# A change to a kernel

A Trainium2 kernel in Tile for eight cores. Each change is traced through the code before it is run; then its result is given, and at the end why.

## The inputs

From the reference program:

~~~python
D_MODEL = 1024
BATCH = 1
SEQ = 256
DEPTH = 2
HEAD_DIM = 64
MOBA_HEADS = D_MODEL // (2 * HEAD_DIM)
NSA_HEADS = D_MODEL // (2 * HEAD_DIM)
NSA_KV_GROUPS = 2
NSA_HPG = NSA_HEADS // NSA_KV_GROUPS
MOBA_BLOCK = 256
MOBA_TOPK = 3
CMP_LEN = 32
CMP_STRIDE = 16
SLC_BLOCK = 64
SLC_TOPN = 16
WINDOW = 512
Q_CHUNK = 128
RMS_EPS = 1e-6
NEG = -1e9
FORCE_BONUS = 1e4
MOBA_W = MOBA_HEADS * HEAD_DIM
NSA_W = NSA_HEADS * HEAD_DIM
KV_W = NSA_KV_GROUPS * HEAD_DIM
SPLITS = [MOBA_W] * 4 + [NSA_W] + [KV_W] * 6 + [3 * NSA_HEADS] + [NSA_W]
D_IN = sum(SPLITS)
kernel_name = "hybrid_moba_nsa_sandwich_adaln"
_drawn_inputs = setup_float32
def setup_float32(seed: int = 0) -> dict:
    key = jax.random.key(0)
    ks = jax.random.split(key, 16)
    L, D, dh = DEPTH, D_MODEL, HEAD_DIM
    nrm = lambda k, shape, s: jax.random.normal(k, shape, jnp.float32) * s
    return {
        "x": nrm(ks[0], (BATCH, SEQ, D), 1.0),
        "c": nrm(ks[1], (BATCH, D), 1.0),
        "w_ada": nrm(ks[2], (L, D, 3 * D), D ** -0.5),
        "b_ada": nrm(ks[3], (L, 3 * D), 0.01),
        "g_pre": 1.0 + nrm(ks[4], (L, D), 0.1),
        "g_post": 1.0 + nrm(ks[5], (L, D), 0.1),
        "w_in": nrm(ks[6], (L, D, D_IN), D ** -0.5),
        "w_out": nrm(ks[7], (L, D, D), D ** -0.5),
        "pe_k": nrm(ks[8], (L, CMP_LEN, dh), 0.1),
        "pe_v": nrm(ks[9], (L, CMP_LEN, dh), 0.1),
        "w_ck1": nrm(ks[10], (L, CMP_LEN * dh, dh), (CMP_LEN * dh) ** -0.5),
        "w_ck2": nrm(ks[11], (L, dh, dh), dh ** -0.5),
        "w_cv1": nrm(ks[12], (L, CMP_LEN * dh, dh), (CMP_LEN * dh) ** -0.5),
        "w_cv2": nrm(ks[13], (L, dh, dh), dh ** -0.5),
    }
def setup_float32(seed=0):
    import zlib
    import numpy as np
    out = dict(_drawn_inputs(seed))
    spreads = {}
    factors = {'b_ada': 3.149, 'pe_k': 8.0}
    for name, (base, spread) in spreads.items():
        noise = np.random.default_rng([zlib.crc32(name.encode()), seed]).standard_normal(out[name].shape)
        drawn = base * np.exp(spread * noise) if base else spread * noise
        out[name] = __import__('jax').numpy.asarray(drawn.astype(out[name].dtype))
    for name, factor in factors.items():
        out[name] = (out[name] * factor).astype(out[name].dtype)
    return out
def setup_inputs():
    return {k: jnp.asarray(v).astype(jnp.bfloat16) for k, v in setup_float32(0).items()}
~~~

## The kernel

This version passes the check below.

~~~python
import numpy as np
import ml_dtypes
from concourse import mybir, bass
BF = mybir.dt.bfloat16
F32 = mybir.dt.float32
ACT = mybir.ActivationFunctionType
OP = mybir.AluOpType
AX = mybir.AxisListType
NEG = -float(2 ** 30)
EPS = 1e-6
C_B = 0
C_BC = 384
C_SEL = 416
C_GM = 544
C_X = 546
TBW = 610
def input_shard_spec():
    return {
        "w_ada": (None, None, ("core_a", "core_b", "hbm")),
        "b_ada": (None, ("core_a", "core_b", "hbm")),
    }
def _tables():
    ta = np.zeros((128, 256), np.float32)
    p = np.arange(128)
    ta[p, p] = 1.0
    ta[:, 128:256] = (p[:, None] % 32 == p[None, :] % 32)
    tb = np.zeros((8, 128, TBW), np.float32)
    pos = np.arange(256)
    for c in range(8):
        sl = 2.0 ** (-(c + 1))
        t = tb[c]
        q0, q1 = pos[:128], pos[128:]
        def bias(q, k):
            return np.where(q[:, None] >= k[None, :], sl * k[None, :], NEG)
        t[:, 0:128] = bias(q0, q0)
        t[:, 128:384] = bias(q1, pos)
        kp = 16 * np.arange(15) + 31
        cb = np.full((256, 16), NEG)
        cb[:, :15] = np.where(pos[:, None] >= kp[None, :], sl * kp[None, :], NEG)
        cb[:31, 15] = 0.0
        t[:, C_BC:C_BC + 16] = cb[:128]
        t[:, C_BC + 16:C_BC + 32] = cb[128:]
        g = c // 4
        for d in range(64):
            t[d, C_SEL + 64 * g + d] = 1.0
        t[:, C_GM + g] = 0.125
        for u in range(32):
            tok = 32 * c + u
            t[tok % 128, C_X + 32 * (tok // 128) + u] = 1.0
    return ta.astype(ml_dtypes.bfloat16), tb.astype(ml_dtypes.bfloat16)
def kernel(tc, ins, outs):
    nc = tc.nc
    ta_np, tb_np = _tables()
    ta_d = nc.inline_tensor(ta_np, name="tab_a")
    tb_d = nc.inline_tensor(tb_np, name="tab_b")
    pid = nc.sync.partition_id()
    pid_g = nc.gpsimd.partition_id()
    V, S, P, G = nc.vector, nc.scalar, nc.tensor, nc.gpsimd
    SYNC = mybir.DependencyInfo(mybir.DependencyClass.Sync, mybir.DependencyReason.DATA)
    def nm_of(i):
        return (getattr(i, "ins", None) or i).name
    def gate(dma, after):
        tc.add_manual_dep(getattr(dma, "ins", None) or dma, nm_of(after), SYNC, reason="pace the loads")
    with tc.sbuf_pool(name="sbuf", bufs=1) as sb, tc.psum_pool(name="ps", bufs=1) as pp, tc.manual_schedule():
        def T(shape, dt, name):
            return sb.tile(shape, dt, name=name)
        def PS(name):
            return pp.tile([128, 512], F32, name="bank" + name)
        def PSB(name):
            return pp.tile([128, 512], F32, name="bank" + name)[:].bitcast(BF)
        ct = T([128, 8], BF, "ct")
        tabA = T([128, 256], BF, "tabA")
        tabB = T([128, TBW], BF, "tabB")
        wada = [T([128, 8, 384], BF, f"wada{l}") for l in range(2)]
        xr = T([128, 2, 1024], BF, "xr")
        rows = T([38, 128], BF, "rows")
        rowp = T([4, 2, 128], BF, "rowp")
        WKV = [T([128, 8, 99], BF, f"wkv{l}") for l in range(2)]
        WQ = [T([128, 8, 128], BF, f"wq{l}") for l in range(2)]
        WV = [T([128, 8, 128], BF, f"wv{l}") for l in range(2)]
        WZ = [T([128, 8, 128], BF, f"wz{l}") for l in range(2)]
        WC1 = [T([32, 2, 2, 4, 64], BF, f"wc1{l}") for l in range(2)]
        WC2 = [T([128, 64], BF, f"wc2{l}") for l in range(2)]
        WO = [T([128, 8, 1024], BF, f"wo{l}") for l in range(2)]
        gates = {}
        ones = T([128, 512], BF, "ones")
        V.memset(ones[:], 1.0)
        dum = T([128, 1], F32, "dum")
        S.activation(dum[:], ones[:, 0:1], ACT.Exp)
        A = nc.scalar.dma_start
        A(out=tabA[:], in_=ta_d[:, :])
        D = nc.sync.dma_start
        D(out=ct[:], in_=ins["c"][0].rearrange("(p k) -> p k", p=128))
        for a in range(2):
            D(out=xr[:, a, :], in_=ins["x"][0, 128 * a:128 * a + 128, :])
        wa = [ins["w_ada"][l].rearrange("(p k) c -> p k c", p=128) for l in range(2)]
        def ld_ada(l, h):
            return D(out=wada[l][:, 4 * h:4 * h + 4, :], in_=wa[l][:, 4 * h:4 * h + 4, :])
        ld_ada(0, 0)
        ld_ada(0, 1)
        def ld_small():
            for v, nm in enumerate(("pe_k", "pe_v")):
                src = ins[nm].rearrange("l (a i) d -> i (l a) d", a=2)[bass.ds(pid * 2, 2)]
                D(out=rowp[:, :, 64 * v:64 * v + 64], in_=src.rearrange("j q d -> q j d"))
        def seg(l, dst, base, width, k0=0, k1=8):
            wi = ins["w_in"][l].rearrange("(k p) c -> p k c", p=128)
            return D(out=dst[:, k0:k1, :], in_=wi[:, k0:k1, bass.ds(pid * width + base, width)])
        def ld_kv(l):
            seg(l, WKV[l][:, :, 64:96], 2560, 32)
            seg(l, WKV[l][:, :, 0:64], 2816, 64)
            seg(l, WKV[l][:, :, 96:99], 3328, 3)
        def ld_qk(l):
            return seg(l, WQ[l][:, :, 0:64], 0, 64), seg(l, WQ[l][:, :, 64:128], 512, 64)
        def ld_vq(l):
            return seg(l, WV[l][:, :, 0:64], 1024, 64), seg(l, WV[l][:, :, 64:128], 2048, 64)
        def ld_z(l):
            return seg(l, WZ[l][:, :, 0:64], 1536, 64), seg(l, WZ[l][:, :, 64:128], 3352, 64)
        def ld_c1(l, q=D, pd=pid):
            for v, nm in enumerate(("w_ck1", "w_cv1")):
                src = ins[nm][l].rearrange("(a r) e -> r a e", a=2)[bass.ds(pd * 128, 128)].rearrange("(x d) a e -> d a x e", d=32)
                for a in range(2):
                    q(out=WC1[l][:, v, a, :, :], in_=src[:, a])
        def ld_c2(l):
            D(out=WC2[l][0:64, :], in_=ins["w_ck2"][l])
            D(out=WC2[l][64:128, :], in_=ins["w_cv2"][l])
        def ld_o(l, q):
            i, hh = q // 2, q % 2
            src = ins["w_out"][l, 512 * hh + 256 * i:512 * hh + 256 * i + 256, :].rearrange("(k p) c -> p k c", p=64)
            return D(out=WO[l][64 * hh:64 * hh + 64, 4 * i:4 * i + 4, :], in_=src)
        def ld_tab():
            return D(out=tabB[:], in_=tb_d[bass.ds(pid, 1), :, :].rearrange("a p f -> p (a f)"))
        mhalf = T([128, 2], F32, "mhalf")
        G.memset(mhalf[:], -0.5)
        epsr = T([128, 4], F32, "epsr")
        G.memset(epsr[:], 0.0)
        G.memset(epsr[:, 0:1], EPS)
        G.memset(epsr[:, 3:4], EPS)
        Vm = [T([128, 2, 64], BF, f"vm{l}") for l in range(2)]
        Vn = [T([128, 4, 64], BF, f"vn{l}") for l in range(2)]
        Vc = [T([16, 64], BF, f"vc{l}") for l in range(2)]
        kcm = [T([64, 16], BF, f"kcm{l}") for l in range(2)]
        for l in range(2):
            G.memset(Vc[l][:], 0.0)
            G.memset(kcm[l][:], 0.0)
        ld_c1(0, nc.gpsimd.dma_start, pid_g)
        idb = tabA[:, 0:128]
        btf = T([128, 128], F32, "btf")
        gm = T([64, 2], F32, "gm")
        mod_l = [T([128, 3], F32, f"modl{l}") for l in range(2)]
        mod_e = [T([128, 8, 3], F32, f"mode{l}") for l in range(2)]
        kc_l = [T([32, 8, 32], BF, f"kcl{l}") for l in range(2)]
        kc_e = [T([32, 8, 32], BF, f"kce{l}") for l in range(2)]
        kv_l = [T([64, 256], BF, f"kvl{l}") for l in range(2)]
        kv_e = [T([64, 8, 256], BF, f"kve{l}") for l in range(2)]
        hid_l = [T([128, 8, 15], BF, f"hidl{l}") for l in range(2)]
        hid_e = [T([128, 8, 15], BF, f"hide{l}") for l in range(2)]
        yT_l = [T([128, 8, 32], BF, f"ytl{l}") for l in range(2)]
        yT_e = [T([128, 8, 32], BF, f"yte{l}") for l in range(2)]
        hT0 = T([128, 8, 256], BF, "hT0")
        h_l = [T([128, 4, 32], BF, f"hl{i}") for i in range(2)]
        h_e = [T([128, 8, 4, 32], BF, f"he{i}") for i in range(2)]
        xo_l = T([128, 256], BF, "xol")
        xo_e = T([128, 8, 256], BF, "xoe")
        def warm(n, bank="F"):
            if n:
                w = PS(bank)
                for _ in range(n):
                    P.matmul(w[:, 0:512], ones[:, 0:128], ones[:], start=True, stop=True)
        shared = [t[:] for t in (*mod_e, *kc_e, *kv_e, *hid_e, *yT_e, *h_e, xo_e)]
        nsem = len(shared) + 3
        with tc.collective(replica_groups=[list(range(8))], shared_outs=shared, sems=nsem) as cc:
            sems = list(cc.sems)
            def ag(dst, src, pat="R p f -> S p R f"):
                sem = sems.pop(0)
                n = cc.remote_dma_broadcast_einops(dst, src, remote_sem=sem, repeat=pat)
                cc.wait_inc(sem, n, acquire=[dst])
            def a2a(dst, src, pat="R p S f -> S p R f"):
                sem = sems.pop(0)
                n = cc.remote_dma_broadcast_einops(dst, src, remote_sem=sem, rearrange=pat)
                cc.wait_inc(sem, n, acquire=[dst])
            ld_kv(0)
            ld_small()
            warm(9, "H")
            cs = T([128, 8], BF, "cs")
            cth = T([128, 8], F32, "cth")
            S.activation(cth[:], ct[:], ACT.Tanh, scale=0.5)
            A(out=rows[32:38, :], in_=ins["b_ada"].rearrange("l (k p) -> (l k) p", p=128))
            A(out=rows[0:16, :], in_=ins["g_pre"].rearrange("l (k p) -> (l k) p", p=128))
            A(out=rows[16:32, :], in_=ins["g_post"].rearrange("l (k p) -> (l k) p", p=128))
            V.scalar_tensor_tensor(cth[:], cth[:], 1.0, ct[:], OP.add, OP.mult)
            V.tensor_scalar(cs[:], cth[:], 0.5, None, OP.mult)
            rT = T([128, 38], F32, "rT")
            rTb = T([32, 32], BF, "rTb")
            a_t = [T([128, 8], F32, f"a{l}") for l in range(2)]
            s_t = [None, None]
            gg = [T([128, 256], F32, f"gg{l}") for l in range(2)]
            gc = [T([128, 8], F32, f"gc{l}") for l in range(2)]
            gb = [T([128, 2, 4, 32], BF, f"gb{l}") for l in range(2)]
            mod_ps = {}
            def mod_mm(l, bank, h):
                if h == 0:
                    mod_ps[l] = PS(bank)
                for m in range(3):
                    for k in range(4 * h, 4 * h + 4):
                        gates[f"mm{l}{h}{m}"] = P.matmul(mod_ps[l][:, m:m + 1], wada[l][:, k, 128 * m:128 * m + 128], cs[:, k:k + 1], start=(k == 0 and m == 0), stop=(k == 7), skip_group_check=True)
            def mod_add(l):
                V.tensor_tensor(mod_l[l][:], mod_ps[l][:, 0:3], rT[:, 32 + 3 * l:35 + 3 * l], OP.add)
            def mod_as(l):
                e = mod_e[l][:].rearrange("p r m -> p (r m)")
                V.scalar_tensor_tensor(a_t[l][:], e[:, 8:16], 1.0, rT[:, 8 * l:8 * l + 8], OP.add, OP.mult)
                s_t[l] = e[:, 0:8]
            def mod_gb(l):
                e = mod_e[l][:].rearrange("p r m -> p (r m)")
                G.tensor_tensor(gc[l][:], e[:, 16:24], rT[:, 16 + 8 * l:24 + 8 * l], OP.mult)
                G.tensor_copy(gb[l][:], gc[l][:].rearrange("p (j h) -> p h j", h=2).unsqueeze(3).to_broadcast([128, 2, 4, 32]))
            def mod_gg(l, bank):
                ps = PS(bank)
                for hh in range(2):
                    P.matmul(ps[:, 128 * hh:128 * hh + 128], gb[l][:, hh, :, :].rearrange("p j t -> p (j t)"), idb, start=True, stop=True)
                return lambda: S.copy(gg[l][:], ps[:, 0:256])
            junk = T([128, 1024], BF, "junk")
            junk1 = T([128, 1024], BF, "junk1")
            junk2 = T([128, 256], F32, "junk2")
            ss0 = T([128, 2], F32, "ss0")
            r0v = T([128, 2], F32, "r0v")
            r0 = T([128, 2], F32, "r0")
            xn = T([128, 2, 1024], BF, "xn")
            xT = T([128, 8, 256], BF, "xT")
            V.scalar_tensor_tensor(junk1[:], xr[:, 0, :], 1.0, xr[:, 0, :], OP.mult, OP.mult, accum_out=ss0[:, 0:1])
            S.activation(junk[:], xr[:, 1, :], ACT.Square, accum_out=ss0[:, 1:2])
            for tt in range(2):
                V.tensor_scalar(r0v[:, tt:tt + 1], ss0[:, tt:tt + 1], 1.0 / 1024, EPS, OP.mult, OP.add)
                G.tensor_tensor(r0[:, tt:tt + 1], r0v[:, tt:tt + 1], mhalf[:, 0:1], OP.pow)
            G.tensor_scalar(btf[:], tabA[:, 128:256], 1.0 / 1024, None, OP.mult)
            for tt in range(2):
                V.tensor_scalar(xn[:, tt, :], xr[:, tt, :], r0[:, tt:tt + 1], None, OP.mult)
            warm(3, "H")
            tb = [PSB("F"), PSB("E"), PSB("G")]
            def x_T(tt):
                for k in range(8):
                    b, o = (tt, k) if tt == 0 else (1 + k // 4, k % 4)
                    P.transpose(tb[b][:, 128 * o:128 * o + 128], xn[:, tt, 128 * k:128 * k + 128], idb)
            mod_mm(0, "A", 0)
            x_T(0)
            ps_r = PSB("B")
            P.transpose(ps_r[:, 0:38], rows[:], idb[0:38, 0:38])
            mod_mm(0, "A", 1)
            x_T(1)
            V.tensor_copy(rT[:], ps_r[:, 0:38])
            S.copy(xT[:, :, 0:128], tb[0][:].rearrange("p (k t) -> p k t", k=8))
            mod_add(0)
            ag(mod_e[0][:], mod_l[0][:])
            gate(ld_qk(0)[0], gates["mm011"])
            seg(0, WV[0][:, :, 64:128], 2048, 64)
            seg(0, WV[0][:, :, 0:64], 1024, 64)
            ld_tab()
            ld_c2(0)
            V.tensor_copy(xT[:, 0:4, 128:256], tb[1][:, 0:512].rearrange("p (k t) -> p k t", k=4))
            S.copy(xT[:, 4:8, 128:256], tb[2][:, 0:512].rearrange("p (k t) -> p k t", k=4))
            warm(6, "H")
            mod_as(0)
            for k in range(8):
                if k in (1, 5):
                    S.activation(hT0[:, k, :], xT[:, k, :], ACT.Identity, bias=s_t[0][:, k:k + 1], scale=a_t[0][:, k:k + 1])
                elif k in (3, 7):
                    G.tensor_scalar(hT0[:, k, :], xT[:, k, :], a_t[0][:, k:k + 1], s_t[0][:, k:k + 1], OP.mult, OP.add)
                else:
                    V.tensor_scalar(hT0[:, k, :], xT[:, k, :], a_t[0][:, k:k + 1], s_t[0][:, k:k + 1], OP.mult, OP.add)
            xcur = T([128, 256], F32, "xcur0")
            h4_ = [T([128, 4, 15], F32, f"h4{l}") for l in range(2)]
            junk3 = T([128, 256], F32, "junk3")
            hb = [T([128, 1], F32, f"hb{l}") for l in range(2)]
            def mk_pe(bank):
                ps = PS(bank)
                for vh in range(4):
                    for j in range(2):
                        P.matmul(ps[0:32, 8 * vh + 4 * j:8 * vh + 4 * j + 4], rowp[:, j, 32 * vh:32 * vh + 32], idb[0:4, 0:4], start=True, stop=True)
                V.tensor_copy(rTb[:], ps[0:32, 0:32])
            def mk_hb(l, bank):
                ps = PS(bank)
                for v in range(2):
                    for x in range(8):
                        o = 16 * v + 8 * (x % 2) + 4 * ((x // 2) % 2) + 2 * l + x // 4
                        P.matmul(ps[64 * v:64 * v + 64, 0:1], WC1[l][:, v, x // 4, x % 4, :], rTb[:, o:o + 1], start=(x == 0), stop=(x == 7))
                V.tensor_copy(hb[l][:], ps[:, 0:1])
            for l in range(2):
                KO = list(range(8)) if l == 0 else [0, 2, 4, 6, 1, 3, 5, 7]
                hT = [(hT0[:, k, :] if l == 0 else h_e[k % 2][:, :, k // 2, :]) for k in range(8)]
                def proj(ps, W, lo, hi, p0=0, k0=0, k1=8):
                    for ki in range(k0, k1):
                        k = KO[ki]
                        mm = P.matmul(ps[p0:p0 + hi - lo, 0:256], W[:, k, lo:hi], hT[k], start=(ki == 0), stop=(ki == 7))
                    return mm
                ps_kv, ps_kc = PS("A"), PS("D")
                for k in KO:
                    P.matmul(ps_kv[0:64, 0:256], WKV[l][:, k, 0:64], hT[k], start=(k == KO[0]), stop=(k == KO[7]))
                    P.matmul(ps_kc[64:99, 0:256], WKV[l][:, k, 64:99], hT[k], start=(k == KO[0]), stop=(k == KO[7]))
                gates[f"kc{l}"] = V.tensor_copy(kc_l[l][:].rearrange("p s (i j) -> p s i j", j=2), ps_kc[64:96, 0:256].rearrange("p (i s j) -> p s i j", s=8, j=2))
                gates[f"kv{l}"] = S.copy(kv_l[l][:], ps_kv[0:64, 0:256])
                a2a(kc_e[l][:], kc_l[l][:])
                ag(kv_e[l][:], kv_l[l][:])
                if l == 0:
                    mod_gb(0)
                kv = kv_e[l]
                gate(ld_z(l)[0], gates[f"kc{l}"])
                ps_q, ps_k = PS("B"), PS("C")
                for k in KO:
                    P.matmul(ps_q[0:64, 0:256], WQ[l][:, k, 0:64], hT[k], start=(k == KO[0]), stop=(k == KO[7]))
                    P.matmul(ps_k[64:128, 0:256], WQ[l][:, k, 64:128], hT[k], start=(k == KO[0]), stop=(k == KO[7]))
                Qm = T([64, 256], BF, f"qm{l}")
                Km = T([64, 256], BF, f"km{l}")
                Qg = T([64, 2, 256], BF, f"qg{l}")
                vmT = T([64, 256], BF, f"vmt{l}")
                gT = T([3, 256], BF, f"gT{l}")
                S.copy(gT[:], ps_kc[96:99, 0:256])
                V.tensor_scalar(Qm[:], ps_q[0:64, 0:256], 0.125, None, OP.mult)
                S.copy(Km[:], ps_k[64:128, 0:256])
                if l == 0:
                    mk_pe("F")
                ps_v = PS("E")
                proj(ps_v, WV[l], 0, 128)
                if l == 0:
                    mk_hb(0, "F")
                if l == 0:
                    S.copy(gm[:], tabB[0:64, C_GM:C_GM + 2])
                def new_mx(nm):
                    return T([128, 2], F32, f"mx{nm}{l}"), T([128, 2], F32, f"sm{nm}{l}"), T([128, 2], F32, f"rc{nm}{l}")
                def st_bias(b):
                    s = PS(b)
                    P.matmul(s[:, 0:384], idb, tabB[:, C_B:C_B + 384], start=True, stop=False, skip_group_check=True)
                    return s
                def st_S(s, qk):
                    for i, (q, k) in enumerate(qk):
                        last = i == len(qk) - 1
                        P.matmul(s[:, 0:128], q[:, 0:128], k[:, 0:128], start=False, stop=last, skip_group_check=True)
                        P.matmul(s[:, 128:384], q[:, 128:256], k[:, 0:256], start=False, stop=last, skip_group_check=True)
                def st_max(s, mx, tt):
                    V.reduce_max(mx[0][:, tt:tt + 1], s[:, 128 * tt:128 + 256 * tt], AX.X, negate=True)
                def st_exp(s, mx, p, tt):
                    S.activation(p[:, 128 * tt:128 + 256 * tt], s[:, 128 * tt:128 + 256 * tt], ACT.Exp, bias=mx[0][:, tt:tt + 1], accum_out=mx[1][:, tt:tt + 1])
                def st_rec(mx, g=None):
                    V.reciprocal(mx[2][:], mx[1][:])
                    if g is not None:
                        V.tensor_tensor(mx[2][:], mx[2][:], g, OP.mult)
                def st_scale(mx, p, eng=V):
                    for tt in range(2):
                        ps = p[:, 128 * tt:128 + 256 * tt]
                        eng.tensor_scalar(ps, ps, mx[2][:, tt:tt + 1], None, OP.mult)
                def new_p(nm):
                    return T([128, 384], BF, f"p{nm}{l}"), T([128, 384], BF, f"pt{nm}{l}")
                def st_T(b, p):
                    t = PSB(b)
                    for i in range(3):
                        P.transpose(t[:, 128 * i:128 * i + 128], p[:, 128 * i:128 * i + 128], idb)
                    return t
                def st_PV(o, pt, v0, v1, first, last):
                    P.matmul(o[:, 0:256], v0, pt[:, 0:256], start=first, stop=False, skip_group_check=True)
                    P.matmul(o[:, 128:256], v1, pt[:, 256:384], start=False, stop=last, skip_group_check=True)
                mx_m, mx_0, mx_1, mx_c = new_mx("m"), new_mx("n0"), new_mx("n1"), new_mx("c")
                (p_m, pt_m), (p_0, pt_0), (p_1, pt_1) = new_p("m"), new_p("n0"), new_p("n1")
                ps_h = PS("B")
                kcv = kc_e[l][:].rearrange("p (v g h) (i j) -> p v g h i j", v=2, g=2, j=2)
                for v in range(2):
                    for x in range(8):
                        a, jj, h = x // 4, (x // 2) % 2, x % 2
                        gates[f"hm{l}"] = P.matmul(ps_h[64 * v:64 * v + 64, 0:30], WC1[l][:, v, a, x % 4, :], kcv[:, v, :, h, a:a + 15, jj], start=(x == 0), stop=(x == 7))
                s_m = st_bias("G")
                st_S(s_m, [(Qm, Km)])
                S.activation(Qg[:, 0, :], ps_v[64:128, 0:256], ACT.Copy, scale=gm[:, 0:1])
                gates[f"hid{l}"] = S.activation(
                    hid_l[l][:].rearrange("p (g r) t -> p g r t", g=2),
                    ps_h[:, 0:30].rearrange("p (g t) -> p g t", g=2).unsqueeze(2).to_broadcast([128, 2, 4, 15]),
                    ACT.Identity, bias=hb[l][:])
                a2a(hid_e[l][:], hid_l[l][:])
                S.activation(Qg[:, 1, :], ps_v[64:128, 0:256], ACT.Copy, scale=gm[:, 1:2])
                st_max(s_m, mx_m, 0)
                st_max(s_m, mx_m, 1)
                V.tensor_copy(vmT[:], ps_v[0:64, 0:256])
                for i in range(4):
                    r = ld_o(l, i)
                    if i == 0:
                        gate(r, gates[f"hm{l}"])
                s_0 = st_bias("H")
                s_1 = st_bias("D")
                st_exp(s_m, mx_m, p_m, 0)
                st_exp(s_m, mx_m, p_m, 1)
                Kn = lambda q: [(Qg[:, g, :], kv[:, 2 * q + g, :]) for g in range(2)]
                st_S(s_0, Kn(0))
                st_S(s_1, Kn(2))
                st_max(s_0, mx_0, 0)
                st_max(s_0, mx_0, 1)
                ps_t = PSB("C")
                for tt in range(2):
                    P.transpose(ps_t[:, 64 * tt:64 * tt + 64], vmT[:, 128 * tt:128 * tt + 128], idb[0:64, 0:64])
                st_max(s_1, mx_1, 0)
                st_max(s_1, mx_1, 1)
                ps_g = PS("A")
                for tt in range(2):
                    P.matmul(ps_g[:, 256 + 3 * tt:259 + 3 * tt], gT[:, 128 * tt:128 * tt + 128], idb[0:3, 0:3], start=True, stop=True)
                for b in range(2):
                    for tt in range(2):
                        for g in range(2):
                            P.matmul(ps_g[:, 128 * b + 64 * tt:128 * b + 64 * tt + 64], kv[:, 2 + 4 * b + g, 128 * tt:128 * tt + 128], tabB[0:64, C_SEL + 64 * g:C_SEL + 64 * g + 64], start=(g == 0), stop=(g == 1))
                st_exp(s_0, mx_0, p_0, 0)
                gt = T([128, 2, 3], F32, f"gt{l}")
                S.activation(gt[:], ps_g[:, 256:262].rearrange("p (t j) -> p t j", t=2), ACT.Tanh, scale=0.5)
                st_exp(s_0, mx_0, p_0, 1)
                st_exp(s_1, mx_1, p_1, 0)
                ps_z = PS("E")
                proj(ps_z, WZ[l], 0, 128)
                hx = T([128, 15], F32, f"hx{l}")
                h2 = T([128, 15], F32, f"h2{l}")
                hg = T([128, 15], BF, f"hg{l}")
                h4 = T([128, 4, 15], F32, f"h4{l}")
                G.tensor_tensor(h4[:], hid_e[l][:, 0:4, :], hid_e[l][:, 4:8, :], OP.add)
                G.tensor_tensor(h4[:, 0:2, :], h4[:, 0:2, :], h4[:, 2:4, :], OP.add)
                G.tensor_tensor(hx[:], h4[:, 0, :], h4[:, 1, :], OP.add)
                G.tensor_tensor(h2[:], hx[:], hx[:], OP.mult)
                G.tensor_scalar(h2[:], h2[:], 0.044715, 1.0, OP.mult, OP.add)
                G.tensor_tensor(h2[:], h2[:], hx[:], OP.mult)
                V.tensor_scalar(Vm[l][:], ps_t[:, 0:128].rearrange("p (t d) -> p t d", t=2), 0.5, None, OP.mult)
                st_rec(mx_m)
                V.tensor_scalar(gt[:], gt[:], 1.0, 0.25, OP.add, OP.mult)
                st_scale(mx_m, p_m, G)
                st_rec(mx_0, gt[:, :, 1])
                st_scale(mx_0, p_0)
                S.activation(h2[:], h2[:], ACT.Tanh, scale=0.7978845608028654)
                st_exp(s_1, mx_1, p_1, 1)
                V.scalar_tensor_tensor(hg[:], h2[:], 1.0, hx[:], OP.add, OP.mult)
                t_0 = st_T("G", p_0)
                ps_c = PS("B")
                P.matmul(ps_c[0:64, 0:15], WC2[l][0:64, :], hg[0:64, :], start=True, stop=True)
                P.matmul(ps_c[0:15, 64:128], hg[64:128, :], WC2[l][64:128, :], start=True, stop=True)
                st_rec(mx_1, gt[:, :, 2])
                V.tensor_scalar(kcm[l][:, 0:15], ps_c[0:64, 0:15], 0.5, None, OP.mult)
                S.copy(Vn[l][:], ps_g[:, 0:256].rearrange("p (a d) -> p a d", a=4))
                warm(1, "D")
                s_c = PS("C")
                P.matmul(s_c[:, 0:32], idb, tabB[:, C_BC:C_BC + 32], start=True, stop=False, skip_group_check=True)
                for tt in range(2):
                    for g in range(2):
                        P.matmul(s_c[:, 16 * tt:16 * tt + 16], Qg[:, g, 128 * tt:128 * tt + 128], kcm[l][:], start=False, stop=(tt == 1 and g == 1), skip_group_check=True)
                t_m = st_T("F", p_m)
                warm(1, "D")
                S.copy(pt_0[:], t_0[:, 0:384])
                sz = T([128, 256], F32, f"sz{l}")
                S.activation(sz[:], ps_z[:, 0:256], ACT.Tanh, scale=0.5)
                V.reduce_max(mx_c[0][:], s_c[:, 0:32].rearrange("p (t f) -> p t f", t=2), AX.X, negate=True)
                p_c = T([128, 2, 16], BF, f"pc{l}")
                pt_c = T([16, 256], BF, f"ptc{l}")
                for tt in range(2):
                    S.activation(p_c[:, tt, :], s_c[:, 16 * tt:16 * tt + 16], ACT.Exp, bias=mx_c[0][:, tt:tt + 1], accum_out=mx_c[1][:, tt:tt + 1])
                V.tensor_scalar(Vc[l][0:15, :], ps_c[0:15, 64:128], 0.5, None, OP.mult)
                st_scale(mx_1, p_1)
                V.scalar_tensor_tensor(sz[:], sz[:], 1.0, ps_z[:, 0:256], OP.add, OP.mult)
                S.copy(pt_m[:], t_m[:, 0:384])
                t_1 = st_T("H", p_1)
                V.reciprocal(mx_c[2][:], mx_c[1][:])
                V.tensor_tensor(p_c[:], p_c[:], gt[:, :, 0].unsqueeze(2).to_broadcast([128, 2, 16]), OP.mult)
                V.tensor_tensor(p_c[:], p_c[:], mx_c[2][:].unsqueeze(2).to_broadcast([128, 2, 16]), OP.mult)
                S.copy(pt_1[:], t_1[:, 0:384])
                o = PS("A")
                o_m, o_n = o[0:64, 0:256], o[64:128, 0:256]
                st_PV(o_m, pt_m, Vm[l][:, 0, :], Vm[l][:, 1, :], True, True)
                st_PV(o_n, pt_0, Vn[l][:, 0, :], Vn[l][:, 1, :], True, False)
                t_c = PSB("D")
                for tt in range(2):
                    P.transpose(t_c[0:16, 128 * tt:128 * tt + 128], p_c[:, tt, :], idb)
                V.tensor_copy(pt_c[:], t_c[0:16, 0:256])
                st_PV(o_n, pt_1, Vn[l][:, 2, :], Vn[l][:, 3, :], False, False)
                gates[f"yt{l}"] = P.matmul(o_n, Vc[l][:], pt_c[:], start=False, stop=True, skip_group_check=True)
                if l == 0:
                    ps_x = PS("D")
                    for tt in range(2):
                        for j in range(4):
                            P.matmul(ps_x[32 * j:32 * j + 32, 0:256], tabB[:, C_X + 32 * tt:C_X + 32 * tt + 32], xr[:, tt, 256 * j:256 * j + 256], start=(tt == 0), stop=(tt == 1))
                if l == 0:
                    ev_gg = mod_gg(0, "B")
                V.tensor_tensor(yT_l[l][:].rearrange("p a b -> p (a b)"), o[:, 0:256], sz[:], OP.mult)
                a2a(yT_e[l][:], yT_l[l][:])
                if l == 0:
                    gate(ld_ada(1, 0), gates["yt0"])
                    ld_ada(1, 1)
                    ld_kv(1)
                    ld_qk(1)
                    ld_c1(1)
                    ld_c2(1)
                    seg(1, WV[1][:, :, 64:128], 2048, 64)
                    S.copy(xcur[:], ps_x[:, 0:256])
                    ev_gg()
                    sx = T([128, 1], F32, "sx0")
                    S.activation(junk[:, 0:256], xcur[:], ACT.Square, accum_out=sx[:])
                    warm(1)
                else:
                    warm(4)
                ps_o = PS("C")
                for k in range(8):
                    for j in range(4):
                        P.matmul(ps_o[32 * j:32 * j + 32, 0:256], yT_e[l][:, k, :], WO[l][:, k, 256 * j:256 * j + 256], start=(k == 0), stop=(k == 7))
                t1 = T([128, 256], F32, f"t1{l}")
                stt = T([128, 4], F32, f"stt{l}")
                st2 = T([128, 4], F32, f"st2{l}")
                rp = T([128, 1], F32, f"rp{l}")
                ns = 4 if l == 0 else 1
                if l == 0:
                    V.tensor_tensor(t1[:], ps_o[:, 0:256], gg[l][:], OP.mult)
                    S.activation(junk[:, 0:256], ps_o[:, 0:256], ACT.Square, accum_out=stt[:, 0:1])
                    G.tensor_copy(stt[:, 3:4], sx[:])
                    V.scalar_tensor_tensor(junk2[:], xcur[:], 2.0, t1[:], OP.mult, OP.mult, accum_out=stt[:, 1:2])
                    S.activation(junk3[:], t1[:], ACT.Square, accum_out=stt[:, 2:3])
                else:
                    S.activation(junk[:, 0:256], ps_o[:, 0:256], ACT.Square, accum_out=stt[:, 0:1])
                    V.tensor_tensor(t1[:], ps_o[:, 0:256], gg[l][:], OP.mult)
                if l == 0:
                    warm(1)
                    mod_mm(1, "A", 0)
                ps = PS("G")
                P.matmul(ps[:, 0:ns], btf[:], stt[:, 0:ns], start=True, stop=True)
                V.tensor_tensor(st2[:, 0:ns], ps[:, 0:ns], epsr[:, 0:ns], OP.add)
                G.tensor_tensor(rp[:], st2[:, 0:1], mhalf[:, 0:1], OP.pow)
                if l == 0:
                    mod_mm(1, "A", 1)
                    mod_add(1)
                    ag(mod_e[1][:], mod_l[1][:])
                    warm(4)
                    u1 = T([128, 1], F32, "u1")
                    r1 = T([128, 1], F32, "r1")
                    dg = T([128, 128], BF, "dg")
                    V.scalar_tensor_tensor(u1[:], st2[:, 2:3], rp[:], st2[:, 1:2], OP.mult, OP.add)
                    V.scalar_tensor_tensor(u1[:], u1[:], rp[:], st2[:, 3:4], OP.mult, OP.add)
                    G.tensor_tensor(r1[:], u1[:], mhalf[:, 0:1], OP.pow)
                    xn1 = T([128, 256], F32, "xn1")
                    hb1 = T([128, 256], BF, "hb1")
                    V.scalar_tensor_tensor(xn1[:], t1[:], rp[:], xcur[:], OP.mult, OP.add)
                    S.copy(hb1[:], xn1[:])
                    xcur = xn1
                    V.tensor_scalar(dg[:], idb, r1[:], None, OP.mult)
                    ps_t = [PS("E"), PS("H")]
                    for hh in range(2):
                        P.matmul(ps_t[hh][:, 0:128], hb1[:, 128 * hh:128 * hh + 128], dg[:], start=True, stop=True)
                    mod_as(1)
                    tmp = [T([128, 4, 32], F32, f"tmp{hh}") for hh in range(2)]
                    bc = lambda v, hh: v.rearrange("p (j h) -> p h j", h=2)[:, hh, :].unsqueeze(2).to_broadcast([128, 4, 32])
                    for hh in range(2):
                        V.tensor_tensor(tmp[hh][:], ps_t[hh][:, 0:128].rearrange("p (j t) -> p j t", j=4), bc(a_t[1][:], hh), OP.mult)
                    for hh in range(2):
                        gates["hl"] = V.tensor_tensor(h_l[hh][:], tmp[hh][:], bc(s_t[1], hh), OP.add)
                        ag(h_e[hh][:].rearrange("p r k t -> p r (k t)"), h_l[hh][:].rearrange("p k t -> p (k t)"))
                    gate(seg(1, WV[1][:, :, 0:64], 1024, 64), gates["hl"])
                    mod_gb(1)
                    warm(3)
                    mk_hb(1, "A")
                    mod_gg(1, "C")()
                    warm(1)
                else:
                    V.scalar_tensor_tensor(xo_l[:], t1[:], rp[:], xcur[:], OP.mult, OP.add)
                    for q in range(4):
                        sl = slice(32 * q, 32 * q + 32)
                        ag(xo_e[sl], xo_l[sl, :])
        for j in range(4):
            eng = nc.sync if j % 2 == 0 else nc.scalar
            eng.dma_start(out=outs[0][0].rearrange("(r t) f -> t r f", t=32)[:, :, 256 * j:256 * j + 256], in_=xo_e[32 * j:32 * j + 32, :, :])
~~~

## The check

Each version is built for the chip and then run in the instruction-level simulator with its race detector on. The run must end, and the outputs must be finite and agree with the reference within bounds. A version can fail by a data race, a semaphore race, a deadlock, NaN or inf, wrong values, a read of memory that it has not written, or a refusal by the build. The simulator fills memory that was never written with NaN and refuses most reads of bytes that still belong to an earlier tile. Tile gives a tile its slot at its first write; tiles of one tag take their slots in the order in which the code first writes them, while other ready work may be reordered; a deadlock over slots is found when the kernel is built.

## Change 1, to the kernel above

~~~diff
--- before.py
+++ after.py
@@ -55,6 +55,7 @@
     tb_d = nc.inline_tensor(tb_np, name="tab_b")
     pid = nc.sync.partition_id()
     pid_g = nc.gpsimd.partition_id()
+    pid_a = nc.scalar.partition_id()
     V, S, P, G = nc.vector, nc.scalar, nc.tensor, nc.gpsimd
     SYNC = mybir.DependencyInfo(mybir.DependencyClass.Sync, mybir.DependencyReason.DATA)
     def nm_of(i):
@@ -100,8 +101,8 @@
         ld_ada(0, 1)
         def ld_small():
             for v, nm in enumerate(("pe_k", "pe_v")):
-                src = ins[nm].rearrange("l (a i) d -> i (l a) d", a=2)[bass.ds(pid * 2, 2)]
-                D(out=rowp[:, :, 64 * v:64 * v + 64], in_=src.rearrange("j q d -> q j d"))
+                src = ins[nm].rearrange("l (a i) d -> i (l a) d", a=2)[bass.ds(pid_a * 2, 2)]
+                A(out=rowp[:, :, 64 * v:64 * v + 64], in_=src.rearrange("j q d -> q j d"))
         def seg(l, dst, base, width, k0=0, k1=8):
             wi = ins["w_in"][l].rearrange("(k p) c -> p k c", p=128)
             return D(out=dst[:, k0:k1, :], in_=wi[:, k0:k1, bass.ds(pid * width + base, width)])
@@ -179,7 +180,6 @@
                 n = cc.remote_dma_broadcast_einops(dst, src, remote_sem=sem, rearrange=pat)
                 cc.wait_inc(sem, n, acquire=[dst])
             ld_kv(0)
-            ld_small()
             warm(9, "H")
             cs = T([128, 8], BF, "cs")
             cth = T([128, 8], F32, "cth")
@@ -187,6 +187,7 @@
             A(out=rows[32:38, :], in_=ins["b_ada"].rearrange("l (k p) -> (l k) p", p=128))
             A(out=rows[0:16, :], in_=ins["g_pre"].rearrange("l (k p) -> (l k) p", p=128))
             A(out=rows[16:32, :], in_=ins["g_post"].rearrange("l (k p) -> (l k) p", p=128))
+            ld_small()
             V.scalar_tensor_tensor(cth[:], cth[:], 1.0, ct[:], OP.add, OP.mult)
             V.tensor_scalar(cs[:], cth[:], 0.5, None, OP.mult)
             rT = T([128, 38], F32, "rT")
@@ -257,7 +258,23 @@
             ld_c2(0)
             V.tensor_copy(xT[:, 0:4, 128:256], tb[1][:, 0:512].rearrange("p (k t) -> p k t", k=4))
             S.copy(xT[:, 4:8, 128:256], tb[2][:, 0:512].rearrange("p (k t) -> p k t", k=4))
-            warm(6, "H")
+            hb = [T([128, 1], F32, f"hb{l}") for l in range(2)]
+            def mk_pe(bank):
+                ps = PS(bank)
+                for vh in range(4):
+                    for j in range(2):
+                        P.matmul(ps[0:32, 8 * vh + 4 * j:8 * vh + 4 * j + 4], rowp[:, j, 32 * vh:32 * vh + 32], idb[0:4, 0:4], start=True, stop=True)
+                S.copy(rTb[:], ps[0:32, 0:32])
+            def mk_hb(l, bank):
+                ps = PS(bank)
+                for v in range(2):
+                    for x in range(8):
+                        o = 16 * v + 8 * (x % 2) + 4 * ((x // 2) % 2) + 2 * l + x // 4
+                        P.matmul(ps[64 * v:64 * v + 64, 0:1], WC1[l][:, v, x // 4, x % 4, :], rTb[:, o:o + 1], start=(x == 0), stop=(x == 7))
+                return lambda: V.tensor_copy(hb[l][:], ps[:, 0:1])
+            mk_pe("D")
+            warm(1, "H")
+            ev_hb = mk_hb(0, "H")
             mod_as(0)
             for k in range(8):
                 if k in (1, 5):
@@ -269,20 +286,6 @@
             xcur = T([128, 256], F32, "xcur0")
             h4_ = [T([128, 4, 15], F32, f"h4{l}") for l in range(2)]
             junk3 = T([128, 256], F32, "junk3")
-            hb = [T([128, 1], F32, f"hb{l}") for l in range(2)]
-            def mk_pe(bank):
-                ps = PS(bank)
-                for vh in range(4):
-                    for j in range(2):
-                        P.matmul(ps[0:32, 8 * vh + 4 * j:8 * vh + 4 * j + 4], rowp[:, j, 32 * vh:32 * vh + 32], idb[0:4, 0:4], start=True, stop=True)
-                V.tensor_copy(rTb[:], ps[0:32, 0:32])
-            def mk_hb(l, bank):
-                ps = PS(bank)
-                for v in range(2):
-                    for x in range(8):
-                        o = 16 * v + 8 * (x % 2) + 4 * ((x // 2) % 2) + 2 * l + x // 4
-                        P.matmul(ps[64 * v:64 * v + 64, 0:1], WC1[l][:, v, x // 4, x % 4, :], rTb[:, o:o + 1], start=(x == 0), stop=(x == 7))
-                V.tensor_copy(hb[l][:], ps[:, 0:1])
             for l in range(2):
                 KO = list(range(8)) if l == 0 else [0, 2, 4, 6, 1, 3, 5, 7]
                 hT = [(hT0[:, k, :] if l == 0 else h_e[k % 2][:, :, k // 2, :]) for k in range(8)]
@@ -296,6 +299,8 @@
                     P.matmul(ps_kv[0:64, 0:256], WKV[l][:, k, 0:64], hT[k], start=(k == KO[0]), stop=(k == KO[7]))
                     P.matmul(ps_kc[64:99, 0:256], WKV[l][:, k, 64:99], hT[k], start=(k == KO[0]), stop=(k == KO[7]))
                 gates[f"kc{l}"] = V.tensor_copy(kc_l[l][:].rearrange("p s (i j) -> p s i j", j=2), ps_kc[64:96, 0:256].rearrange("p (i s j) -> p s i j", s=8, j=2))
+                if l == 0:
+                    ev_hb()
                 gates[f"kv{l}"] = S.copy(kv_l[l][:], ps_kv[0:64, 0:256])
                 a2a(kc_e[l][:], kc_l[l][:])
                 ag(kv_e[l][:], kv_l[l][:])
@@ -315,12 +320,8 @@
                 S.copy(gT[:], ps_kc[96:99, 0:256])
                 V.tensor_scalar(Qm[:], ps_q[0:64, 0:256], 0.125, None, OP.mult)
                 S.copy(Km[:], ps_k[64:128, 0:256])
-                if l == 0:
-                    mk_pe("F")
                 ps_v = PS("E")
                 proj(ps_v, WV[l], 0, 128)
-                if l == 0:
-                    mk_hb(0, "F")
                 if l == 0:
                     S.copy(gm[:], tabB[0:64, C_GM:C_GM + 2])
                 def new_mx(nm):
@@ -405,9 +406,8 @@
                 gt = T([128, 2, 3], F32, f"gt{l}")
                 S.activation(gt[:], ps_g[:, 256:262].rearrange("p (t j) -> p t j", t=2), ACT.Tanh, scale=0.5)
                 st_exp(s_0, mx_0, p_0, 1)
-                st_exp(s_1, mx_1, p_1, 0)
                 ps_z = PS("E")
-                proj(ps_z, WZ[l], 0, 128)
+                proj(ps_z, WZ[l], 0, 128, 0, 0, 4)
                 hx = T([128, 15], F32, f"hx{l}")
                 h2 = T([128, 15], F32, f"h2{l}")
                 hg = T([128, 15], BF, f"hg{l}")
@@ -418,55 +418,55 @@
                 G.tensor_tensor(h2[:], hx[:], hx[:], OP.mult)
                 G.tensor_scalar(h2[:], h2[:], 0.044715, 1.0, OP.mult, OP.add)
                 G.tensor_tensor(h2[:], h2[:], hx[:], OP.mult)
+                S.activation(h2[:], h2[:], ACT.Tanh, scale=0.7978845608028654)
+                st_exp(s_1, mx_1, p_1, 0)
+                st_exp(s_1, mx_1, p_1, 1)
                 V.tensor_scalar(Vm[l][:], ps_t[:, 0:128].rearrange("p (t d) -> p t d", t=2), 0.5, None, OP.mult)
                 st_rec(mx_m)
                 V.tensor_scalar(gt[:], gt[:], 1.0, 0.25, OP.add, OP.mult)
                 st_scale(mx_m, p_m, G)
                 st_rec(mx_0, gt[:, :, 1])
+                V.scalar_tensor_tensor(hg[:], h2[:], 1.0, hx[:], OP.add, OP.mult)
                 st_scale(mx_0, p_0)
-                S.activation(h2[:], h2[:], ACT.Tanh, scale=0.7978845608028654)
-                st_exp(s_1, mx_1, p_1, 1)
-                V.scalar_tensor_tensor(hg[:], h2[:], 1.0, hx[:], OP.add, OP.mult)
-                t_0 = st_T("G", p_0)
                 ps_c = PS("B")
                 P.matmul(ps_c[0:64, 0:15], WC2[l][0:64, :], hg[0:64, :], start=True, stop=True)
                 P.matmul(ps_c[0:15, 64:128], hg[64:128, :], WC2[l][64:128, :], start=True, stop=True)
-                st_rec(mx_1, gt[:, :, 2])
                 V.tensor_scalar(kcm[l][:, 0:15], ps_c[0:64, 0:15], 0.5, None, OP.mult)
-                S.copy(Vn[l][:], ps_g[:, 0:256].rearrange("p (a d) -> p a d", a=4))
-                warm(1, "D")
+                V.tensor_scalar(Vc[l][0:15, :], ps_c[0:15, 64:128], 0.5, None, OP.mult)
                 s_c = PS("C")
                 P.matmul(s_c[:, 0:32], idb, tabB[:, C_BC:C_BC + 32], start=True, stop=False, skip_group_check=True)
+                t_0 = st_T("G", p_0)
                 for tt in range(2):
                     for g in range(2):
                         P.matmul(s_c[:, 16 * tt:16 * tt + 16], Qg[:, g, 128 * tt:128 * tt + 128], kcm[l][:], start=False, stop=(tt == 1 and g == 1), skip_group_check=True)
+                S.copy(Vn[l][:], ps_g[:, 0:256].rearrange("p (a d) -> p a d", a=4))
+                proj(ps_z, WZ[l], 0, 128, 0, 4, 8)
                 t_m = st_T("F", p_m)
-                warm(1, "D")
-                S.copy(pt_0[:], t_0[:, 0:384])
-                sz = T([128, 256], F32, f"sz{l}")
-                S.activation(sz[:], ps_z[:, 0:256], ACT.Tanh, scale=0.5)
+                st_rec(mx_1, gt[:, :, 2])
                 V.reduce_max(mx_c[0][:], s_c[:, 0:32].rearrange("p (t f) -> p t f", t=2), AX.X, negate=True)
                 p_c = T([128, 2, 16], BF, f"pc{l}")
                 pt_c = T([16, 256], BF, f"ptc{l}")
                 for tt in range(2):
                     S.activation(p_c[:, tt, :], s_c[:, 16 * tt:16 * tt + 16], ACT.Exp, bias=mx_c[0][:, tt:tt + 1], accum_out=mx_c[1][:, tt:tt + 1])
-                V.tensor_scalar(Vc[l][0:15, :], ps_c[0:15, 64:128], 0.5, None, OP.mult)
                 st_scale(mx_1, p_1)
-                V.scalar_tensor_tensor(sz[:], sz[:], 1.0, ps_z[:, 0:256], OP.add, OP.mult)
-                S.copy(pt_m[:], t_m[:, 0:384])
+                sz = T([128, 256], F32, f"sz{l}")
+                S.activation(sz[:], ps_z[:, 0:256], ACT.Tanh, scale=0.5)
+                V.tensor_copy(pt_0[:], t_0[:, 0:384])
                 t_1 = st_T("H", p_1)
                 V.reciprocal(mx_c[2][:], mx_c[1][:])
                 V.tensor_tensor(p_c[:], p_c[:], gt[:, :, 0].unsqueeze(2).to_broadcast([128, 2, 16]), OP.mult)
                 V.tensor_tensor(p_c[:], p_c[:], mx_c[2][:].unsqueeze(2).to_broadcast([128, 2, 16]), OP.mult)
+                S.copy(pt_m[:], t_m[:, 0:384])
                 S.copy(pt_1[:], t_1[:, 0:384])
+                V.scalar_tensor_tensor(sz[:], sz[:], 1.0, ps_z[:, 0:256], OP.add, OP.mult)
                 o = PS("A")
                 o_m, o_n = o[0:64, 0:256], o[64:128, 0:256]
-                st_PV(o_m, pt_m, Vm[l][:, 0, :], Vm[l][:, 1, :], True, True)
                 st_PV(o_n, pt_0, Vn[l][:, 0, :], Vn[l][:, 1, :], True, False)
                 t_c = PSB("D")
                 for tt in range(2):
                     P.transpose(t_c[0:16, 128 * tt:128 * tt + 128], p_c[:, tt, :], idb)
                 V.tensor_copy(pt_c[:], t_c[0:16, 0:256])
+                st_PV(o_m, pt_m, Vm[l][:, 0, :], Vm[l][:, 1, :], True, True)
                 st_PV(o_n, pt_1, Vn[l][:, 2, :], Vn[l][:, 3, :], False, False)
                 gates[f"yt{l}"] = P.matmul(o_n, Vc[l][:], pt_c[:], start=False, stop=True, skip_group_check=True)
                 if l == 0:
@@ -522,7 +522,7 @@
                     mod_mm(1, "A", 1)
                     mod_add(1)
                     ag(mod_e[1][:], mod_l[1][:])
-                    warm(4)
+                    warm(5)
                     u1 = T([128, 1], F32, "u1")
                     r1 = T([128, 1], F32, "r1")
                     dg = T([128, 128], BF, "dg")
@@ -549,9 +549,9 @@
                     gate(seg(1, WV[1][:, :, 0:64], 1024, 64), gates["hl"])
                     mod_gb(1)
                     warm(3)
-                    mk_hb(1, "A")
+                    mk_hb(1, "A")()
                     mod_gg(1, "C")()
-                    warm(1)
+                    warm(2)
                 else:
                     V.scalar_tensor_tensor(xo_l[:], t1[:], rp[:], xcur[:], OP.mult, OP.add)
                     for q in range(4):
~~~

### Trace

1. Hunks in order.
   - `pid_a = nc.scalar.partition_id()` is added.
   - `ld_small` moves from `D`/`pid` to `A`/`pid_a`, still filling `rowp`, and its call moves to after the three `rows` loads.
   - `warm(6, "H")` becomes `mk_pe("D")`, `warm(1, "H")`, `ev_hb = mk_hb(0, "H")`. The definitions and `hb` move up, `rTb` is now written by `S.copy`, and `mk_hb` returns its evacuation as a lambda.
   - `ev_hb()` goes after the `kc0` copy; the old calls on bank F go.
   - `st_exp(s_1, …, 0)` moves later. `proj(ps_z…)` splits into k 0..4 and 4..8 (bank E).
   - The l-loop tail is reordered: tanh of `h2`, `hg`, `ps_c` (B), `Vc`, `s_c` (C), `t_0` (G), `t_m` (F), `st_rec(mx_1)`, `sz`, `pt_0` (now on V), `pt_m`. Two `warm(1, "D")` are dropped.
   - On bank A, `o_m` moves after `t_c`.
   - `warm(4)` becomes 5, `mk_hb(1, "A")()` runs its lambda, and `warm(1)` becomes 2.

2. The `rowp` load. Does the Activation queue get a value of its own for the offset? `bass.ds(pid_a * 2, 2)` uses the scalar engine's id and `A` is `nc.scalar.dma_start`, so the register and the issuer match. Core 0 reads i = 0..1, core 3 i = 6..7, core 7 i = 14..15; the dim has 16 entries (32 / a=2). The destination [4,2,64] equals q=4, j=2, d=64. There is no cast and no transpose mode, and the Trainium skill's DMA page gives plain copies to SP and ACT alike. In bounds and legal.

3. Is `rowp` written before `mk_pe` reads it? `ld_small()` stands after `A(out=rows[16:32, :]…)` and both v halves run, covering columns 0..64 and 64..128. `mk_pe` comes later in program order, so the reads become dependencies on those DMAs. The ACT queue ahead of it holds only `dum`, `tabA`, `cth` (needs `ct`, an ungated sync load) and three `rows` loads. Nothing there waits on PE.

4. `mk_pe("D")`: vh 0 writes columns 0..7, vh 1 writes 8..15, vh 3 writes 24..31, so `ps[0:32, 0:32]` is full before `S.copy(rTb[:], …)`. Each matmul is a single start/stop, so bits cleared by a later start harm nothing. ScalarE may read PSUM and write bf16 to SBUF. Bank D has no earlier tile; the next is `ps_kc`, whose first matmul must follow the S copy. That copy waits only on `rowp` and PE work already issued, so no cycle forms.

5. `mk_hb(0, "H")` reads `WC1[0]`, loaded by gpsimd DMAs with no gate, and `rTb`. For v=0: x=0 gives o=0; x=3 gives 8+4=12; x=7 gives 8+4+1=13. For v=1, x=7 gives 29. All lie under 32. The v=0 group lies on partitions 0..63 and v=1 on 64..127, so starts do not touch each other's quadrants. `start=(x == 0)` and `stop=(x == 7)` close each group.

6. Can bank H trap PE? The tile from `mk_hb` stays live until `ev_hb()`, a V copy after the `kc0` copy. V before that needs `ps_kc`, which PE produces in bank D. The next H tile is `s_0 = st_bias("H")`, written much later in code order, after `ev_hb`. So PE reaches `ps_kc` without needing H, V evacuates, then H is free. `hb[0]` is written by V before the S activation into `hid_l[0]`; the true dependency is recorded. `hb[1]` comes from `mk_hb(1, "A")()` with the parentheses present; the bank A tile `mod_ps[1]` was read by `mod_add(1)` earlier.

7. Do late sync loads block this new early PE work? `ld_qk(0)` waits on `mm011` and `ld_z(0)` on `kc0`. `rowp` is on ACT and `WC1[0]` on gpsimd, so neither lies behind a gate. `mm011` and its predecessors precede `mk_pe` on PE.

8. The split projection: first call ki 0..3 with start at ki=0, second ki 4..7 with stop at 7; `KO[ki]` for l=1 gives 0,2,4,6 then 1,3,5,7. Each k appears once. Between them PE writes B, C and G, not E. The sz tanh and the later V read of `ps_z` both come after the second half in code.

9. The tail, queue by queue for a cycle. S: gt tanh, exp s_0, `h2` tanh (needs the G chain from `hid_e`), exp s_1 twice, Vn, exp p_c, sz tanh, pt_m, pt_1. V: Vm, rec m, gt, rec 0, hg, scale p_0, kcm, Vc, rec 1, max, scale p_1, pt_0, recip c, two p_c products, sz, pt_c. PE: ps_c, s_c bias, t_0, s_c products, ps_z, t_m, t_1, PV. hg waits on S tanh; ps_c on hg; t_0 on scale p_0; s_c products on kcm; max on s_c; p_c exp on max; t_1 on scale p_1. Every edge points to an item already reachable.

10. Are values read too early? `gt` is scaled before `st_rec(mx_0, …)`. `mx_1` sums come from both exps before `st_rec(mx_1)`. `p_1` is scaled after it. `kcm` column 15 and `Vc` row 15 keep their memset zeros. `s_c` in bank C follows the Vm read of `ps_t`. `t_0` in G follows the exps of `s_m`; `t_1` in H follows those of `s_0`; `t_c` in D those of `s_1`.

11. Bank A: `o_n` now opens first, and `o_m` starts while `o_n` still expects `pt_1` and `Vc`. Does `o_m`'s start clear `o_n`'s bits and lose the `pt_0` part? The Trainium skill's PSUM page says the zero region is the bank times the 32-partition quadrants written. `o_m` writes partitions 0..63, quadrants 0 and 1; `o_n` sits in 2 and 3. `ps_o` has the same interleaving: j=1 starts on partitions 32..63 after j=0 has begun and j=0 accumulates at k=1. The partial sum survives.

12. Bank A's earlier tile `ps_g` has its last read in the S copy into `Vn`, ahead of `o` in code; `o_n` needs `Vn` anyway. `V.tensor_copy(pt_0[:], t_0…)` is a PSUM read by V into SBUF, legal. The extra warms use bank F, whose `t_m` was already copied out. Dropping the D warms takes away only scratch writes.

13. Weighing: no step left a fault. The riskiest access is the `o_m` start inside the open `o_n` group, closed by `o_m, o_n = o[0:64, 0:256], o[64:128, 0:256]`, which puts them in disjoint quadrants. Next is the H tile held across to `ev_hb()`, closed by `s_0` coming later. The forecast is a pass.

Verdict before the run: it passes the check (chance of passing: 90 in 100).

### Result

The version passed the check.

## Why change 1 passed

A near version deadlocked:

~~~text
concourse.bass_interp.DeadlockException: Deadlock detected!
Tile bankD_353 (needed by I-355, InstMatmult from kernel.py::300) is waiting for a slot of tag 'bankD' (without tag= or offset=, a tile's tag is its name) of pool 'ps' (bufs=1); all of that tag's slots are held by bankD_322.
If the tiles on a line above must be live at the same time, raise bufs= for their tag or give some of them another tag.
Core 0, ins I-356, InstMatmult from kernel.py::299 deadlocked waiting for instruction I-355, InstMatmult from kernel.py::300 to start in instruction I-356
[cut]
~~~

From that version to this one:

~~~diff
--- before.py
+++ after.py
@@ -275,5 +275,5 @@
             mk_pe("D")
             warm(1, "H")
-            ev_hb = mk_hb(0, "D")
+            ev_hb = mk_hb(0, "H")
             mod_as(0)
             for k in range(8):
~~~

The easiest place to break was the PSUM tile that `mk_hb` leaves open. Its evacuation is now a lambda, called as `ev_hb()` after the V copy recorded in `gates[f"kc{l}"]`. That copy reads `ps_kc`, which lives in bank D. So the `mk_hb` tile must not occupy the slot that `ps_kc` needs.

`ev_hb = mk_hb(0, "H")` keeps it off. The next tile of bank H is `s_0 = st_bias("H")`, written after `ev_hb()` in the code, so the slot is free by then.

The near version differs only in `mk_hb(0, "D")`. Its message says that `bankD_353`, needed by matmul I-355, waits for a slot held by `bankD_322`. Line 300 is the `ps_kc` matmul, so `ps_kc` is the waiter. The one line that differs takes the `mk_hb` tile off bank D and the deadlock is gone, while the `mk_pe` tile is in bank D in both versions, so the `mk_hb` tile is the holder. The release needs `ev_hb()` on V, which follows the copy that needs the matmul: a cycle over one slot, as `bufs=1` allows no second. I-356, the next `ps_kv` matmul on PE, is stuck behind I-355. `mk_pe("D")` is harmless, because `S.copy(rTb[:], …)` evacuates it at once.

The message shows the limit: with `bufs=1` a tag has one slot, and the next tile of that tag waits until the tile that holds it is released, here after `ev_hb()`.

The trace in hindsight. The forecast was right. Step 6 decided it: the bank H tile stays live until `ev_hb()`, the only PSUM tile that V must read between the `mk_hb` matmuls and `ev_hb()` is `ps_kc` in bank D, and `s_0` comes later. The near version's deadlock confirms that this was the place to test. Step 11's doubt, a start on `o_m` inside the open `o_n` group, is settled in the simulator by the pass and on the chip by the Trainium skill's PSUM page, since the two lie in separate quadrants. Recounting offsets 0, 12, 13 and 29, the `rowp` ranges, the queue orders of step 9 and the bank reuse of step 10 changes nothing.

To carry over. When a PSUM tile's evacuation is deferred past later work, check which banks the instructions ahead of it on the evacuating engine need. Where `tc.manual_schedule()` fixes that engine's order, the open tile must not hold the only slot (`bufs=1`) of a tag of which one of those instructions needs a later tile.
